# A change to a kernel

A Trainium2 kernel in raw Bass. Each change is traced through the code before it is run; then its result is given, and at the end why.

## The inputs

From the reference program:

~~~python
D_MODEL = 1024
BATCH = 1
SEQ = 256
DEPTH = 1
EPS = 1e-6
NEG_INF = -1e30
FORCE_BONUS = 1e4
NSA_HEADS = 8
NSA_KV_GROUPS = 2
NSA_HPG = NSA_HEADS // NSA_KV_GROUPS
NSA_HEAD_DIM = 64
CMP_BLOCK = 32
CMP_STRIDE = 16
CMP_HIDDEN = 128
SEL_BLOCK = 64
SEL_TOPK = 16
N_LOCAL_FORCED = 2
WINDOW = 512
SEL_Q_CHUNK = 64
Q_BLOCK = 128
MLA_HEADS = 8
MLA_Q_LORA = 256
MLA_KV_LORA = 128
MLA_NOPE_DIM = 64
MLA_ROPE_DIM = 32
MLA_V_DIM = 64
ROPE_THETA = 10000.0
PEER_HEADS = 8
PEER_N_KEYS = 128
PEER_N_EXPERTS = PEER_N_KEYS * PEER_N_KEYS
PEER_QUERY_DIM = 256
PEER_TOPK = 16
PEER_TOKEN_CHUNK = 256
NSA_Q_W = NSA_HEADS * NSA_HEAD_DIM
NSA_KV_W = NSA_KV_GROUPS * NSA_HEAD_DIM
NSA_GATE_W = 3 * NSA_HEADS
MLA_OUT_W = MLA_HEADS * MLA_V_DIM
IN_SPLITS = (NSA_Q_W, NSA_KV_W, NSA_KV_W, NSA_KV_W, NSA_KV_W, NSA_KV_W, NSA_KV_W, NSA_GATE_W,
             MLA_Q_LORA, MLA_KV_LORA, MLA_ROPE_DIM, D_MODEL, D_MODEL)
IN_WIDTH = sum(IN_SPLITS)
~~~

The reference program's inputs, by name, type and shape:

~~~text
x: float32 [1, 256, 1024]
positions: int32 [1, 256]
norm1_g: float32 [1, 1024]
w_in: float32 [1, 1024, 3768]
nsa_cmp_pos_k: float32 [1, 32, 64]
nsa_cmp_w1_k: float32 [1, 2048, 128]
nsa_cmp_w2_k: float32 [1, 128, 64]
nsa_cmp_pos_v: float32 [1, 32, 64]
nsa_cmp_w1_v: float32 [1, 2048, 128]
nsa_cmp_w2_v: float32 [1, 128, 64]
mla_q_norm_g: float32 [1, 256]
mla_kv_norm_g: float32 [1, 128]
mla_w_uq: float32 [1, 256, 768]
mla_w_ukv: float32 [1, 128, 1024]
w_branch_nsa: float32 [1, 512, 1024]
w_branch_mla: float32 [1, 512, 1024]
w_out: float32 [1, 1024, 1024]
norm2_g: float32 [1, 1024]
peer_w_query: float32 [1, 1024, 2048]
peer_sub_keys_1: float32 [1, 128, 128]
peer_sub_keys_2: float32 [1, 128, 128]
peer_expert_down: float32 [1, 16384, 1024]
peer_expert_up: float32 [1, 16384, 1024]
norm_f_g: float32 [1024]
~~~

## The kernel

This version passes the check below. Parts that the changes do not touch are left out, as marked.

~~~python
from contextlib import ExitStack
import numpy as np
import concourse.bass as bass
from concourse import mybir
F32 = mybir.dt.float32
U32 = mybir.dt.uint32
I32 = mybir.dt.int32
ALU = mybir.AluOpType
ACT = mybir.ActivationFunctionType
AXX = mybir.AxisListType.X
P = 128
DM = 1024
TOK = 256
NT = TOK // P
KC = DM // P
HD = 64
NH = 8
# ... lines 18 to 21 left out
TOP = 16
EPS = 1e-6
NEG = -1e30
LOWEST = -3e38
GELU_C = 0.044715
GELU_S = float(np.sqrt(2.0 / np.pi))
RING = 8
SLOTS = TOP
STEPS = 2 * NH
LAST = STEPS - 1
DIAGS = SLOTS
LAG = 5
PICKS = 4
ADDED = (1, 3, 5, 7, 9, 11)
# ... lines 36 to 41 stand in the diff
CHUNKS = [(C_CQ, MLA_W), (C_KCMP, 512), (C_KWIN, 280), (0, 512)] + [(C_GN + 512 * c, 512) for c in range(4)]
CHUNK_UNITS = (2, 7, 10, 14, 16, 18, 20, 22)
class Steps:
    def __init__(self, eng, sem):
        self.eng, self.sem, self.n, self.turn = eng, sem, 0, 0
    def link(self, ins):
        ins.then_inc(self.sem, 1)
        self.n += 1
        self.eng.wait_ge(self.sem, self.turn + self.n)
# ... lines 51 to 57 left out
def up_place(n):
    if n < TAIL:
        return False, n % RING, n // RING + 1
    i = n - TAIL
    turn, i = i // (2 * RING), i % (2 * RING)
    if i % 2:
        return True, i // 2, STEPS * SLOTS // RING + 1 + turn
    slot = (TAIL + i // 2) % RING
    return False, slot, (TAIL + i // 2) // RING + 1 + turn
def block_program(nc, a, out):
    ctx = ExitStack()
    with ctx:
        def sb(name, words, dt=F32):
            return ctx.enter_context(nc.sbuf_tensor(name, [P, words], dt))
        def sem(name):
            return ctx.enter_context(nc.semaphore(name))
        region_q = sb("region_q", 16384)
        region_w = sb("region_w", 16384)
# ... lines 76 to 88 left out
        banks = [ctx.enter_context(nc.psum_tensor(f"bank{i}", [P, 512], F32)) for i in range(4)]
# ... lines 90 to 92 left out
        def view(t, at, *dims):
            n = int(np.prod(dims))
            v = t[:, at:at + n]
            if len(dims) == 2:
                return v.rearrange("p (a b) -> p a b", a=dims[0])
            if len(dims) == 3:
                return v.rearrange("p (a b c) -> p a b c", a=dims[0], b=dims[1])
            return v
        xs = view(x_sb, 0, 2, 1024)
        gt = view(gates, 0, 2, 2048)
        xTv = view(xT, 0, 8, 256)
        gfb = view(xT, 0, 1024)
        oTv = view(oT, 0, 8, 256)
        win = [view(region_q, 4096 * b, 4096) for b in range(2)]
        def chunk(c):
            return win[c % 2][:, 0:8 * CHUNKS[c][1]].rearrange("p (k n) -> p k n", k=KC)
        at = [8192]
        def in_q(*dims):
            v = view(region_q, at[0], *dims)
            at[0] += int(np.prod(dims))
# ... lines 113 to 115 left out
        S_sb = [in_q(2, 256) for _ in range(2)]
        P_sb = [in_q(2, 256) for _ in range(2)]
        PT_sb = [in_q(512) for _ in range(2)]
        o_nsa = [in_q(512) for _ in range(2)]
        o_tmp = in_q(512)
# ... lines 121 to 127 stand in the diff
        at[0] = 4096
        def in_w(*dims):
            v = view(region_w, at[0], *dims)
            at[0] += int(np.prod(dims))
# ... lines 132 to 136 left out
        w1 = [in_w(16, P) for _ in range(2)]
        kvc = [in_w(256) for _ in range(2)]
        kk = [[in_w(256) for _ in range(2)] for _ in range(2)]
        blk = [in_w(16, 32) for _ in range(2)]
        mla_tok = in_w(2, MLA_W)
        ropt = [in_w(12, 16) for _ in range(2)]
        trig = in_w(2, 2, 16)
        ang = in_w(5, 32)
        pos_row = in_w(2, 16)
# ... lines 146 to 153 stand in the diff
            at[0] += int(np.prod(dims))
            return v
        qT = in_b(4, 256)
        keyT = [in_b(256) for _ in range(2)]
        val = [in_b(2, P) for _ in range(2)]
# ... lines 159 to 173 left out
        at[0] = 0
# ... lines 175 to 185 left out
        soft = [in_b(TOP) for _ in range(2)]
        hdn = in_b(TOP)
        gel = in_b(3, TOP)
        cof = [in_b(TOP) for _ in range(2)]
        diag = in_b(DIAGS, P)
        d_stat = in_b(16)
        assert at[0] <= 6400
# ... lines 193 to 197 left out
        x_in = [sem(f"x_in{t}") for t in range(2)]
        win_in = [sem(f"win_in{b}") for b in range(2)]
        win_q_in = sem("win_q_in")
# ... lines 201 to 207 stand in the diff
        rstd1, rstd_mla, rstd2, rstd3 = (sem(n) for n in ("rstd1", "rstd_mla", "rstd2", "rstd3"))
        ssq = [sem(f"ssq_x{t}") for t in range(2)]
        xn_ready = sem("xn_ready")
        xt_mm, xt_cp = sem("xt_mm"), sem("xt_cp")
        a_mm, a_cp = sem("a_mm"), sem("a_cp")
# ... lines 213 to 226 left out
        ot_mm, ot_cp = sem("ot_mm"), sem("ot_cp")
        y_mm, y_used, merged = sem("y_mm"), sem("y_used"), sem("merged")
        mg_mm, mg_cp, wo_mm, h_ready = sem("mg_mm"), sem("mg_cp"), sem("wo_mm"), sem("h_ready")
# ... lines 230 to 233 left out
        dn_in = [sem(f"dn_in{r}") for r in range(RING)]
        up_in = [sem(f"up_in{r}") for r in range(RING)]
# ... lines 236 to 242 left out
        UNITS = [(kind, t, j) for kind in ("sel", "win", "mla") for t in range(2) for j in range(4)]
        def heads(kind, j):
            return (2 * j, 2 * j + 1) if kind == "mla" else (j, 4 + j)
        def rope_quad(h):
# ... lines 247 to 258 stand in the diff
            return ((4, 5), (0, 1))[t][half]
        def xt2_bank(t, half):
            return ((4, 5), (2, 3))[t][half]
# ... lines 262 to 268 stand in the diff
            return 2 * tile_of(s) + half
        w_in = a["w_in"]
        tok_rows = [slice(t * P, (t + 1) * P) for t in range(2)]
        def normed(t, half):
            return gt[:, t, DM + half * 512:DM + (half + 1) * 512]
# ... lines 274 to 280 stand in the diff
        block = ctx.enter_context(nc.Block())
        @block.sync
        def _(sp):
            def load_chunk(c):
                c0, n = CHUNKS[c]
                if c >= 2:
                    sp.wait_ge(a_mm, CHUNK_UNITS[c - 2])
                if c != 3:
                    sp.dma_start(chunk(c), w_in[:, c0:c0 + n].rearrange("(k p) n -> p k n", p=P)).then_inc(win_in[c % 2], 16)
                    return
                pairs = chunk(c).rearrange("p k (j g c) -> p k j g c", j=4, g=2)
                for g in range(2):
                    for k in range(KC):
                        sp.dma_start(pairs[:, k, :, g, :], w_in[k * P:(k + 1) * P, 256 * g:256 * (g + 1)].rearrange(
                            "p (j c) -> p j c", j=4)).then_inc(win_q_in, 16)
            for t in range(2):
                sp.dma_start(xs[:, t, :], a["x"][tok_rows[t], :]).then_inc(x_in[t], 16)
            load_chunk(0)
            load_chunk(1)
            uq = a["w_uq"].rearrange("(k p) (h c) -> p k h c", p=P, h=NH)
            ukv = a["w_ukv"].rearrange("p (h c) -> p h c", h=NH)
            for k in range(2):
                sp.dma_start(w_uqn[:, k, :].rearrange("p (h c) -> p h c", h=NH), uq[:, k, :, 0:HD]).then_inc(mla_w_in, 16)
                sp.dma_start(w_uqp[:, k, :].rearrange("p (h c) -> p h c", h=NH), uq[:, k, :, HD:QKW]).then_inc(mla_w_in, 16)
            sp.dma_start(w_uk.rearrange("p (h c) -> p h c", h=NH), ukv[:, :, 0:HD]).then_inc(mla_w_in, 16)
            sp.dma_start(w_uv.rearrange("p (h c) -> p h c", h=NH), ukv[:, :, HD:2 * HD]).then_inc(mla_w_in, 16)
            for v, name in enumerate(("w1k", "w1v")):
                sp.dma_start(w1[v], a[name].rearrange("(l p) n -> p l n", p=P)).then_inc(cmp_w_in, 16)
            for c in range(2):
                sp.dma_start(w2kd[:, c * HD:(c + 1) * HD], a["w2k"]).then_inc(cmp_w_in, 16)
            sp.dma_start(w2v, a["w2v"]).then_inc(cmp_w_in, 16)
            load_chunk(2)
            for v in range(2):
                sp.wait_ge(a_cp, 3 + v)
                for g in range(2):
                    rows = slice(g * HD, (g + 1) * HD)
# ... lines 317 to 336 stand in the diff
                sp.wait_ge((out_ready, out_act)[half], (2, 1)[half])
                sp.dma_start(out[tok_rows[1], cols[half]], gt[:, 0, cols[half]]).then_inc(out_sem, 16)
            sp.wait_ge(out_sem, 48)
        @block.gpsimd
        def _(pool):
# ... lines 342 to 347 left out
            def rstd(dst, src, n):
                own.link(pool.tensor_scalar(out=dst, in0=src, scalar1=1.0 / n, scalar2=EPS, op0=ALU.mult, op1=ALU.add))
# ... lines 350 to 375 left out
            for t in range(2):
                for part, width in enumerate((256, 128)):
                    pool.wait_ge(ssq_mla, 2 * t + part + 1)
                    rstd(stat[:, 8 + 2 * t + part:9 + 2 * t + part], stat[:, 4 + 2 * t + part:5 + 2 * t + part], width).then_inc(rstd_mla, 1)
# ... lines 380 to 397 left out
            def rstd_h(t):
                pool.wait_ge(ssq2, 2 * t + 2)
                own.link(pool.tensor_tensor(out=stat[:, 16 + t:17 + t], in0=stat[:, 32 + 2 * t:33 + 2 * t],
                                            in1=stat[:, 33 + 2 * t:34 + 2 * t], op=ALU.add))
                rstd(stat[:, 18 + t:19 + t], stat[:, 16 + t:17 + t], DM).then_inc(rstd2, 1)
            rstd_h(0)
            def gather(row, arrived, table, k, s):
                pool.indirect_dma_start(
                    out=row, out_offset=None, in_=table,
                    in_offset=bass.IndirectOffsetOnAxis(ap=chosen[s % PICKS][:, k:k + 1], axis=0)).then_inc(arrived, 16)
            def down(n):
                s, k = n // SLOTS, n % SLOTS
                if k == 0:
# ... lines 411 to 417 stand in the diff
                if n >= TAIL + 2 * RING:
                    pool.wait_ge(up_used, n - 2 * RING + 1)
                elif low:
                    pool.wait_ge(dn_used, (STEPS - 1) * SLOTS + RING + slot + 1)
                elif n >= TAIL:
                    pool.wait_ge(up_used, TAIL - RING + (n - TAIL) // 2 + 1)
# ... lines 424 to 443 stand in the diff
                    pool.wait_ge(ssq3, 1)
                    rstd(stat[:, 26:27], stat[:, 24:25], DM).then_inc(rstd3, 1)
                up(n)
                if n + SLOTS + LAG < STEPS * SLOTS:
                    down(n + SLOTS + LAG)
            pool.wait_ge(ssq3, 2)
            own.link(pool.tensor_scalar(out=stat[:, 25:26], in0=stat[:, 29:30], scalar1=DM * EPS, scalar2=None, op0=ALU.add))
            pool.wait_ge(ssq3, 3)
            own.link(pool.tensor_scalar(out=stat[:, 27:28], in0=stat[:, 28:29], scalar1=stat[:, 25:26], scalar2=1.0 / DM,
                                        op0=ALU.add, op1=ALU.mult))
            pool.tensor_tensor(out=stat[:, 27:28], in0=stat[:, 27:28], in1=stat[:, 63:64], op=ALU.pow).then_inc(rstd3, 1)
        @block.scalar
        def _(act):
            own = Steps(act, own_act)
            def copy(out_, in_, scale=1.0):
                return act.activation(out_, in_, ACT.Copy, scale=scale)
            act.wait_ge(x_in[1], 16)
            act.activation(gt[:, 1, DM:2 * DM], xs[:, 1, :], ACT.Square, accum_out=stat[:, 1:2]).then_inc(ssq[1], 1)
# ... lines 462 to 470 left out
            def a_unit(u, dst, cols=None, scale=1.0):
                act.wait_ge(a_mm, u + 1)
                w = cols or dst.shape[-1]
                return copy(dst, banks[6 + u % 2][:, 0:w], scale)
            for t in range(2):
                a_unit(t, mla_tok[:, t, :]).then_inc(a_cp, 1)
            act.wait_ge(a_cp, 2)
# ... lines 478 to 482 left out
            a_unit(2, kvc[0]).then_inc(a_cp, 1)
            a_unit(3, kvc[1]).then_inc(a_cp, 1)
            a_unit(4, keyT[0]).then_inc(a_cp, 1)
            for t in range(2):
                a_unit(5 + t, val[0][:, t, :]).then_inc(a_cp, 1)
            a_unit(7, keyT[1]).then_inc(a_cp, 1)
            for t in range(2):
                a_unit(8 + t, val[1][:, t, :], P)
                act.activation(nsag[:, t * 24:(t + 1) * 24], banks[6 + (8 + t) % 2][:, P:P + 24], ACT.Tanh, scale=0.5).then_inc(a_cp, 1)
# ... lines 492 to 502 left out
            for j in range(4):
                a_unit(10 + j, qT[:, j, :], scale=HD ** -0.5).then_inc(a_cp, 1)
            for t, b in enumerate((1, 4)):
# ... lines 506 to 508 left out
                copy(peT[:, 2, tok_rows[t]], src[:, 2, :]).then_inc(pe_cp, 1)
            act.wait_ge(hid_u, 1)
            act.activation(cmpw[:, 2, :], cmpw[:, 1, :], ACT.Tanh, scale=GELU_S).then_inc(hid_t, 1)
            gate_tanh(act, 0)
# ... lines 513 to 517 left out
            gate_tanh(act, 1)
            done = 2
            for n, (kind, t, j) in enumerate(UNITS):
# ... lines 521 to 524 left out
                for e, h in enumerate(heads(kind, j)):
                    at_sum = (n // 4) * 8 + h
                    act.activation(P_sb[n % 2][:, e, 0:K], S_sb[n % 2][:, e, 0:K], ACT.Exp,
                                   bias=mxs[:, 4 * (n % 2) + 2 + e:4 * (n % 2) + 3 + e],
                                   accum_out=sums[:, at_sum:at_sum + 1]).then_inc(p_ready, 1)
# ... lines 530 to 536 stand in the diff
                act.wait_ge(ot_mm, b + 1)
                t, part = b % 2, b // 2
                copy(oTv[:, 4 * part:4 * part + 4, tok_rows[t]], banks[b][:, :].rearrange("p (a b) -> p a b", a=4)).then_inc(ot_cp, 1)
            def mergedT_copy(t):
# ... lines 541 to 547 stand in the diff
                    at_sum = 32 + 2 * t + half
                    act.activation(normed(t, half), xs[:, t, cols[half]], ACT.Square, accum_out=stat[:, at_sum:at_sum + 1]).then_inc(ssq2, 1)
            def normedT_copy(t):
                for half in range(2):
                    act.wait_ge(xt2_mm, 2 * t + half + 1)
                    copy(oTv[:, 4 * half:4 * half + 4, tok_rows[t]],
                         banks[xt2_bank(t, half)][:, :].rearrange("p (a b) -> p a b", a=4)).then_inc(xt2_cp, 1)
            def fill_xn(t):
                for half in range(2):
                    if t == 0:
                        act.wait_ge(xt2_cp, 2)
                    else:
                        act.wait_ge(dn_used, NH * SLOTS)
# ... lines 561 to 567 left out
            def softmax_exp(p):
                act.wait_ge(top_ready, p + 1)
                act.activation(soft[p % 2], ts_v, ACT.Exp, bias=d_stat[:, 0:1], accum_out=d_stat[:, 1:2]).then_inc(exp_ready, 1)
            def gelu_tanh(s):
                act.wait_ge(poly_ready, s + 1)
                act.activation(gel[:, 1, :], gel[:, 0, :], ACT.Tanh, scale=GELU_S).then_inc(tanh_ready, 1)
            def diagonal(k, s):
                if k == 0:
                    act.wait_ge(cof_ready, s + 1)
                if s > 0:
                    act.wait_ge(up_used, (s - 1) * SLOTS + k + 1)
                act.activation(diag[:, k, :], ident[:, :], ACT.Copy, scale=cof[s % 2][:, k:k + 1]).then_inc(diag_ready, 1)
            mergedT_copy(0)
            square_h(0)
            normedT_copy(0)
# ... lines 583 to 595 stand in the diff
                    diagonal(k, s)
                if s == 0:
                    query_copy(3)
# ... lines 599 to 602 left out
                if s == NH + 1:
                    act.wait_ge(hy_ready, 1)
                    act.activation(gt[:, 0, 0:DM], xs[:, 0, :], ACT.Square, accum_out=stat[:, 24:25]).then_inc(ssq3, 1)
                if s + 2 < STEPS:
                    softmax_exp(s + 2)
                if s + 4 < STEPS:
# ... lines 609 to 623 left out
            copy(gt[:, 0, cols[1]], gt[:, 0, cols[1]], stat[:, 27:28]).then_inc(out_act, 1)
        @block.vector
        def _(dve):
# ... lines 627 to 629 left out
            dve.tensor_tensor_reduce(out=gt[:, 0, DM:2 * DM], in0=xs[:, 0, :], in1=xs[:, 0, :], scale=1.0, scalar=0.0,
                                     op0=ALU.mult, op1=ALU.add, accum_out=stat[:, 0:1]).then_inc(ssq[0], 1)
            for t in range(2):
                dve.wait_ge(rstd1, t + 1)
                dve.tensor_scalar(out=gt[:, t, 0:DM], in0=xs[:, t, :], scalar1=stat[:, 2 + t:3 + t], scalar2=None, op0=ALU.mult).then_inc(xn_ready, 1)
# ... lines 635 to 676 left out
            for v in range(2):
                for g in range(2):
                    dve.tensor_tensor(out=blk[v][:, :, 16 * g:16 * g + 15],
                                      in0=bc(kk[v][g][:, 0:1], [[2, 16], [16, 15]]),
                                      in1=bc(pos_row[:, v, 0:1], [[1, 16], [0, 15]]), op=ALU.add).then_inc(blk_ready, 1)
# ... lines 682 to 684 left out
            for t in range(2):
# ... lines 686 to 702 left out
                dve.tensor_tensor(out=x2, in0=x2, in1=ropt[0], op=ALU.add).then_inc(own_dve, 1)
# ... lines 704 to 722 left out
            dve.wait_ge(a_cp, 10)
# ... lines 724 to 752 left out
            def combine(gi):
                kind, t, _ = UNITS[4 * gi]
# ... lines 755 to 763 left out
                dve.tensor_tensor(out=o_nsa[t], in0=o_nsa[t], in1=o_tmp, op=ALU.add).then_inc(o_done, 1)
                dve.wait_ge(o_done, gi + 1)
            N = len(UNITS)
            for n in range(N + 3):
                if 2 <= n < N + 2:
                    m = n - 2
                    w = 2 * (UNITS[m][1] + 1) * P
# ... lines 771 to 774 left out
                if n < N:
                    kind, t, j = UNITS[n]
# ... lines 777 to 780 left out
                    for e, h in enumerate(heads(kind, j)):
                        bias = maskM[:, t * P:t * P + K] if kind == "mla" else biasN[:, h, t * P:t * P + K]
                        m = 4 * (n % 2) + e
                        dve.tensor_tensor_reduce(out=S_sb[n % 2][:, e, 0:K], in0=banks[e][:, 0:K], in1=bias,
                                                 scale=1.0, scalar=LOWEST, op0=ALU.add, op1=ALU.max, accum_out=mxs[:, m:m + 1]).then_inc(own_dve, 1)
                        own.n += 1
                    dve.wait_ge(own_dve, own.n)
                    m = 4 * (n % 2)
# ... lines 789 to 801 stand in the diff
                dve.tensor_tensor(out=part, in0=part, in1=normed(t, half), op=ALU.add).then_inc(merged, 1)
            def residual(t):
                for half in range(2):
                    dve.wait_ge(wo_mm, 2 * t + half + 1)
                    part = xs[:, t, cols[half]]
                    dve.tensor_tensor(out=part, in0=part, in1=banks[wo_bank(t, half)][:, :], op=ALU.add).then_inc(h_ready, 1)
# ... lines 808 to 812 left out
            for n in range(3):
                gated(0, n)
            merge(0, 0)
            gated(0, 3)
            merge(0, 1)
# ... lines 818 to 824 stand in the diff
                yield
                own.wait()
                for values, index, src, scratch in searches:
                    own.mark(dve.match_replace(scratch, values[:, 0:8], src, LOWEST))
                for values, index, src, scratch in searches:
                    own.mark(dve.max_index(index[:, 0:8], values[:, 0:8], src))
                yield
                own.wait()
                for values, index, src, scratch in searches:
# ... lines 834 to 836 left out
                for values, index, src, scratch in searches:
                    own.mark(dve.max_index(index[:, 8:16], values[:, 8:16], scratch))
                yield
            def choose(p):
                dve.wait_ge(key_mm, p + 1)
                yield from top16(*[(top_v[:, half, :], top_i[:, half * TOP:(half + 1) * TOP],
                                    banks[7][:, half * NK:(half + 1) * NK], scrap[:, half * NK:(half + 1) * NK])
                                   for half in range(2)])
                own.wait()
                dve.tensor_copy(top_if.rearrange("p a b -> p (a b)"), top_i[:, :]).then_inc(keys_read, 1)
                own.mark(dve.tensor_tensor(out=cand.rearrange("p (a b) -> p a b", a=TOP), in0=bc(top_v[:, 0, 0:1], [[1, TOP], [0, TOP]]),
                                           in1=bc(top_v[:, 1, 0:1], [[0, TOP], [1, TOP]]), op=ALU.add))
                yield
                own.wait()
                if p > 0:
                    dve.wait_ge(exp_ready, p)
                yield from top16((ts_v, pos_i, cand, scrap2))
                own.wait()
                dve.tensor_scalar(out=d_stat[:, 0:1], in0=ts_v[:, 0:1], scalar1=-1.0, scalar2=None, op0=ALU.mult).then_inc(top_ready, 1)
                own.mark(dve.tensor_scalar(out=ab_i[:, 0:TOP], in0=pos_i[:, :], scalar1=4, scalar2=None, op0=ALU.logical_shift_right))
                own.mark(dve.tensor_scalar(out=ab_i[:, TOP:2 * TOP], in0=pos_i[:, :], scalar1=15, scalar2=None, op0=ALU.bitwise_and))
                yield
                own.wait()
                own.mark(dve.tensor_copy(ab_f.rearrange("p a b -> p (a b)"), ab_i[:, :]))
                yield
                own.wait()
                hot4 = hot.rearrange("p (h a b) -> p h a b", h=2, a=TOP)
                own.mark(dve.tensor_tensor(out=hot4, in0=bc(ab_f[:, 0, 0:1], [[TOP, 2], [1, TOP], [0, TOP]]),
                                           in1=bc(io16[:, 0:1], [[0, 2], [0, TOP], [1, TOP]]), op=ALU.is_equal))
                yield
                own.wait()
                dve.wait_ge(keys_read, p + 1)
                own.mark(dve.tensor_tensor(out=hot4, in0=hot4, in1=bc(top_if[:, 0, 0:1], [[TOP, 2], [0, TOP], [1, TOP]]), op=ALU.mult))
                yield
                own.wait()
                own.mark(dve.tensor_reduce(out=r12.rearrange("p h a -> p (h a)"), in_=hot.rearrange("p (q b) -> p q b", b=TOP), axis=AXX, op=ALU.add))
                yield
                own.wait()
                if p >= PICKS:
                    dve.wait_ge(up_used, (p - PICKS + 1) * SLOTS)
                dve.scalar_tensor_tensor(out=chosen[p % PICKS][:, :], in0=r12[:, 0, :], scalar=float(NK), in1=r12[:, 1, :],
# ... lines 878 to 883 stand in the diff
                link(dve.reciprocal(d_stat[:, 2:3], d_stat[:, 1:2]))
# ... lines 885 to 891 stand in the diff
                dve.wait_ge(dn_used, (s + 1) * SLOTS)
                link(dve.tensor_tensor(out=gel[:, 0, :], in0=hdn, in1=hdn, op=ALU.mult))
                link(dve.tensor_scalar(out=gel[:, 0, :], in0=gel[:, 0, :], scalar1=GELU_C, scalar2=1.0, op0=ALU.mult, op1=ALU.add))
                dve.tensor_tensor(out=gel[:, 0, :], in0=gel[:, 0, :], in1=hdn, op=ALU.mult).then_inc(poly_ready, 1)
                dve.wait_ge(tanh_ready, s + 1)
                link(dve.scalar_tensor_tensor(out=gel[:, 2, :], in0=gel[:, 1, :], scalar=1.0, in1=hdn, op0=ALU.add, op1=ALU.mult))
                if s >= 2:
                    dve.wait_ge(diag_ready, (s - 1) * SLOTS)
                dve.tensor_tensor(out=cof[s % 2], in0=gel[:, 2, :], in1=soft[s % 2], op=ALU.mult).then_inc(cof_ready, 1)
            def add_y(t, half):
                part = xs[:, t, cols[half]]
                return dve.tensor_tensor(out=part, in0=part, in1=banks[2 * t + half][:, :], op=ALU.add)
            def add_row(k, at=slice(0, DM)):
                arrived, count = up_landed(LAST * SLOTS + k)
                dve.wait_ge(arrived, count)
                return dve.scalar_tensor_tensor(out=xs[:, 1, at], in0=up_row(LAST * SLOTS + k, at), scalar=cof[1][:, k:k + 1],
                                                in1=xs[:, 1, at], op0=ALU.mult, op1=ALU.add)
            def norm_f(t, at=slice(0, DM)):
                dve.scalar_tensor_tensor(out=xs[:, t, at], in0=xs[:, t, at], scalar=stat[:, 26 + t:27 + t], in1=gfb[:, at],
                                         op0=ALU.mult, op1=ALU.mult).then_inc(out_ready, 1)
# ... lines 912 to 937 stand in the diff
                        dve.wait_ge(up_used, NH * SLOTS)
                        own.mark(add_y(0, 0))
                        own.mark(add_y(0, 1))
                        own.wait()
                        dve.engine_nop().then_inc(hy_ready, 1)
                    if s == NH + 4 and k == 8:
                        dve.wait_ge(gf_in, 16)
# ... lines 945 to 947 left out
                if s + 1 < STEPS:
# ... lines 949 to 954 left out
            dve.wait_ge(up_used, LAST * SLOTS + len(WEIGHED))
# ... lines 956 to 962 left out
            dve.tensor_tensor(out=gt[:, 0, cols[1]], in0=xs[:, 1, cols[1]], in1=gfb[:, cols[1]], op=ALU.mult).then_inc(hg_ready, 1)
# ... lines 964 to 969 left out
        def _(pe):
            idn = ident[:, :]
            def mm(out_, lhsT, rhs, start=True, stop=True):
                return pe.matmul(out_, lhsT, rhs, start=start, stop=stop)
# ... lines 974 to 986 left out
            def a_bank():
                u = unit[0]
                if u >= 2:
                    pe.wait_ge(a_cp, u - 1)
                unit[0] += 1
                return banks[6 + u % 2]
            def transposed(w, rows):
                b = a_bank()
                for k in range(KC):
                    last = mm(b[:, 0:TOK], rows(w[:, k, :]), xTv[:, k, :], k == 0, k == KC - 1)
                return last.then_inc(a_mm, 1)
            def by_token(w, t, c0, n):
                b = a_bank()
                for k in range(KC):
                    last = mm(b[:, 0:n], xTv[:, k, tok_rows[t]], w[:, k, c0:c0 + n], k == 0, k == KC - 1)
                return last.then_inc(a_mm, 1)
            def arrived(c):
                pe.wait_ge(win_in[c % 2], 16 * (c // 2 + (0 if c % 2 and c > 3 else 1)))
            gate_done = [0]
            def gate_step(upto):
# ... lines 1007 to 1018 stand in the diff
            arrived(0)
            for t in range(2):
                pe.wait_ge(xt_cp, 2 * t + 2)
                by_token(chunk(0), t, 0, MLA_W)
            arrived(1)
            for b in range(3):
                transposed(chunk(1), lambda w, b=b: w[:, b * P:(b + 1) * P])
            for t in range(2):
                by_token(chunk(1), t, 384, P)
# ... lines 1028 to 1032 left out
            arrived(2)
            transposed(chunk(2), lambda w: w[:, 0:P])
            for t in range(2):
                by_token(chunk(2), t, P, P + 24)
# ... lines 1037 to 1057 left out
            for t, b in enumerate((3, 0)):
# ... lines 1059 to 1062 left out
                mm(banks[b][:, :], mlaT[:, 2, tok_rows[t]], w_uv).then_inc(j_mm, 1)
            pe.wait_ge(win_q_in, 16 * 2 * KC)
# ... lines 1065 to 1085 left out
            mm(banks[2][:, 0:32], w2kd, cmpw[:, 4, 0:32]).then_inc(kc_mm, 1)
            mm(banks[2][:, 64:128], hvrep, w2v).then_inc(kc_mm, 1)
# ... lines 1088 to 1109 left out
            for t in range(2):
                pe.wait_ge(ptc_cp, t + 1)
                mm(banks[4 + t][:, :], PTc[:, t * P:(t + 1) * P], VBD).then_inc(oc_mm, 1)
            def scores(n):
# ... lines 1114 to 1124 left out
                if rope_part:
                    for e, h in enumerate(heads(kind, j)):
                        at_ = 32 * rope_quad(h)
# ... lines 1128 to 1131 left out
            def turn(n):
# ... lines 1133 to 1138 left out
                for e in range(2):
                    for c in range(t + 1):
                        at_ = (e * (t + 1) + c) * P
                        last = tr(banks[2 + n % 2][:, at_:at_ + P], P_sb[n % 2][:, e, c * P:(c + 1) * P])
                last.then_inc(pt_mm, 1)
            def values(n):
# ... lines 1145 to 1152 left out
                for e, h in enumerate(heads(kind, j)):
                    for c in range(t + 1):
                        at_ = (e * (t + 1) + c) * P
# ... lines 1156 to 1168 left out
            pe.wait_ge(a_cp, 14)
# ... lines 1170 to 1189 left out
            def branch(t, n):
                part, half = n // 2, n % 2
                pe.wait_ge(ot_cp, 2 * part + t + 1)
                for k in range(4):
                    last = mm(banks[y_bank(t, n)][:, :], oTv[:, 4 * part + k, tok_rows[t]],
                              (wbn, wbm)[part][:, k, half * 512:(half + 1) * 512], k == 0, k == 3)
                last.then_inc(y_mm, 1)
            def mergedT(t):
                for half in range(2):
                    pe.wait_ge(merged, 2 * t + half + 1)
                    for k in range(4):
                        last = tr(banks[mg_bank(t, half)][:, k * P:(k + 1) * P], gt[:, t, (4 * half + k) * P:(4 * half + k + 1) * P])
                    last.then_inc(mg_mm, 1)
            def w_out(t):
                pe.wait_ge(mg_cp, 2 * t + 2)
                for half in range(2):
                    for k in range(KC):
                        last = mm(banks[wo_bank(t, half)][:, :], xTv[:, k, tok_rows[t]], wo[:, k, half * 512:(half + 1) * 512], k == 0, k == KC - 1)
                    last.then_inc(wo_mm, 1)
            def normedT(t):
                for half in range(2):
                    pe.wait_ge(xt2_ready, 2 * t + half + 1)
                    for k in range(4):
                        last = tr(banks[xt2_bank(t, half)][:, k * P:(k + 1) * P],
                                  gt[:, t, DM + (4 * half + k) * P:DM + (4 * half + k + 1) * P])
                    last.then_inc(xt2_mm, 1)
            def query(p):
# ... lines 1217 to 1224 stand in the diff
                if p > 0:
                    pe.wait_ge(qt_cp, p)
                for half in range(2):
                    last = tr(banks[6][:, 256 + half * P:256 + (half + 1) * P], q_tok[:, half * P:(half + 1) * P])
                last.then_inc(qt_mm, 1)
            def key_scores(p):
                pe.wait_ge(qt_cp, p + 1)
                if p > 0:
                    pe.wait_ge(keys_read, p)
                for half in range(2):
                    last = mm(banks[7][:, half * P:(half + 1) * P], q_T[:, half * P:(half + 1) * P], skT[:, half * P:(half + 1) * P])
                last.then_inc(key_mm, 1)
            def weigh(k, s, start=False, stop=(), nth=None):
                pe.wait_ge(diag_ready, s * SLOTS + (k if nth is None else nth) + 1)
                n = s * SLOTS + k
                arrived, count = up_landed(n)
                pe.wait_ge(arrived, count)
                for half in range(2):
                    last = mm(banks[expert_bank(s, half)][:, :], diag[:, k, :], up_row(n, cols[half]), start, half in stop)
                last.then_inc(up_used, 1)
            def weigh_half(k, nth, stop):
                pe.wait_ge(diag_ready, LAST * SLOTS + nth + 1)
                n = LAST * SLOTS + k
                arrived, count = up_landed(n)
                pe.wait_ge(arrived, count)
# ... lines 1250 to 1256 stand in the diff
            for n in range(1, 4):
                branch(0, n)
# ... lines 1259 to 1283 stand in the diff
                    weigh(k, s, start=k == 0 and s % NH == 0, stop=(0, 1) if k == SLOTS - 1 and s == NH - 1 else ())
                    if s == 0 and k == 1:
                        query(3)
                    if s == 0 and k == 2:
                        queryT(3)
                    if s == 0 and k == 3:
                        key_scores(3)
# ... lines 1291 to 1294 left out
                    if s + 4 < STEPS:
                        if k == 5:
                            query(s + 4)
                        if k == 6:
                            queryT(s + 4)
                        if k == 12:
                            key_scores(s + 4)
# ... lines 1302 to 1327 left out
~~~

## The check

Each version is built for the chip and then run in the instruction-level simulator with its race detector on. The run must end, and the outputs must be finite and agree with the reference within bounds. A version can fail by a data race, a semaphore race, a deadlock, NaN or inf, wrong values, a read of memory that it has not written, or a refusal by the build. The simulator fills memory that was never written with NaN and refuses most reads of bytes that still belong to an earlier tile. The race detector takes semaphore waits and drains, with what follows from them, as order. Queue order serves between TensorE's matmuls and transposes, except in the row-tile case below; on another engine it does not order a compute instruction's write after an earlier compute instruction's read, whatever the distance. It also counts as data races, when nothing orders them, two engines on one PSUM bank and 32-partition quadrant, reads included; two matmuls from different row tiles of one tiling mode into one bank and quadrant; and two Pool instructions in which different Q7 cores both read or both write the same 16 partitions, the cores being counted from each operand's start partition. A wait on an engine's compute instruction covers its earlier compute instructions. Most reads of SBUF or PSUM bytes last written under another tensor's name are refused, padding included.

## Change 1, to the kernel above

~~~diff
--- before.py
+++ after.py
@@ -36,6 +36,7 @@
 HALVED = (13, 14, 15)
 WEIGHED = [k for k in range(SLOTS) if k not in ADDED + HALVED]
 TAIL = STEPS * SLOTS - SLOTS - LAG
+HEAD = SLOTS + LAG - RING
 C_KCMP, C_VCMP, C_KSEL, C_VSEL, C_KWIN, C_VWIN, C_GATE, C_CQ, C_GN = (
     512, 640, 768, 896, 1024, 1152, 1280, 1304, 1720)
 MLA_W = 416
@@ -121,7 +122,8 @@
         sk_in = o_tmp[:, 0:256]
         Sc = o_tmp[:, 256:512]
         assert at[0] <= 16384
-        wq = view(region_q, 0, KC, 2048)
+        wq01 = view(region_q, 8192, KC, 512)
+        wq23 = view(region_q, 4096, KC, 512)
         wbn = view(region_w, 0, 4, 1024)
         wbm = view(region_w, 4096, 4, 1024)
         wo = view(region_w, 8192, KC, 1024)
@@ -146,8 +148,9 @@
         w2kd, w2v, hvrep = sb("w2kd", P)[:, :], sb("w2v", HD)[:, :], sb("hvrep", P)[:, :]
         cmpw = view(sb("cmpw", 320), 0, 5, 64)
         assert at[0] <= 16384
-        ring_dn = view(region_w, 0, RING, 1024)
-        ring_up = view(region_w, 8192, RING, 1024)
+        wq47 = view(region_w, 8192, KC, 1024)
+        ring_dn = [view(region_q, 12288 + 1024 * r, 1024) for r in range(4)] + [view(region_q, 1024 * r, 1024) for r in range(4)]
+        ring_up = view(region_w, 0, RING, 1024)
         at[0] = 0
         def in_b(*dims):
             v = view(pool_bd, at[0], *dims)
@@ -201,7 +204,8 @@
         g1_in = sem("g1_in")
         vec_in, mla_w_in, cmp_w_in, g2_in, sk_sem, pos_in = (sem(n) for n in (
             "vec_in", "mla_w_in", "cmp_w_in", "g2_in", "sk_sem", "pos_in"))
-        wbn_in, wbm_in, wo_in, wq_in, gf_in = (sem(n) for n in ("wbn_in", "wbm_in", "wo_in", "wq_in", "gf_in"))
+        wbn_in, wbm_in, wo_in, gf_in = (sem(n) for n in ("wbn_in", "wbm_in", "wo_in", "gf_in"))
+        wq01_in, wq23_in, wq47_in = (sem(n) for n in ("wq01_in", "wq23_in", "wq47_in"))
         kk_in = sem("kk_in")
         id_ready, mask_ready, const_ready = sem("id_ready"), sem("mask_ready"), sem("const_ready")
         sk_mm, sk_cp = sem("sk_mm"), sem("sk_cp")
@@ -247,12 +251,16 @@
             return 2 * (h % 2) + h // 2 % 2
         GATE_MM = 4 * NT * KC
         GATE_HID, GATE_CMP, GATE_PRE = 11, 18, 20
+        GATES = ((0, 0), (0, 1), (1, 0), (1, 1), (2, 0), (3, 0), (2, 1), (3, 1))
+        GATE_EARLY = 6 * KC
         def gate_upto(n):
-            return min(GATE_MM, GATE_PRE + (GATE_MM - GATE_PRE) * (n + 1) // (len(UNITS) + 1))
+            return min(GATE_EARLY, GATE_PRE + (GATE_EARLY - GATE_PRE) * (n + 1) // (len(UNITS) + 1))
+        def gate_bank(v):
+            return 6 + v % 2 if v < 6 else v - 6
         def gate_tanh(act, v):
-            c, t = v // 2, v % 2
+            c, t = GATES[v]
             act.wait_ge(a_mm, 14 + v + 1)
-            act.activation(gt[:, t, 512 * c:512 * (c + 1)], banks[6 + v % 2][:, :], ACT.Tanh, scale=0.5).then_inc(a_cp, 1)
+            act.activation(gt[:, t, 512 * c:512 * (c + 1)], banks[gate_bank(v)][:, :], ACT.Tanh, scale=0.5).then_inc(a_cp, 1)
         def view_trig_in(v):
             return v[:, 3:5, :].rearrange("p c (t f) -> p c t f", t=2)
         def mg_bank(t, half):
@@ -262,7 +270,7 @@
         def wo_bank(t, half):
             return 2 + half
         def y_bank(t, n):
-            return ((4, 6, 7, 5), (0, 1, 2, 3))[t][n]
+            return ((4, 0, 1, 5), (0, 1, 2, 3))[t][n]
         def tile_of(s):
             return s // NH
         def expert_bank(s, half):
@@ -274,7 +282,7 @@
         cols = [slice(half * 512, (half + 1) * 512) for half in range(2)]
         def up_row(n, at=slice(0, DM)):
             low, slot, _ = up_place(n)
-            return (ring_dn if low else ring_up)[:, slot, at]
+            return ring_dn[slot][:, at] if low else ring_up[:, slot, at]
         def up_landed(n):
             low, slot, count = up_place(n)
             return (dn_in if low else up_in)[slot], 16 * count
@@ -317,20 +325,25 @@
                     sp.dma_start(kk[v][g][0:HD, :], kvc[v][rows, :]).then_inc(kk_in, 16)
                     sp.dma_start(kk[v][g][HD:P, 0:TOK - 1], kvc[v][rows, 1:TOK]).then_inc(kk_in, 16)
             load_chunk(3)
-            for c in range(4, 8):
-                load_chunk(c)
-                if c == 5:
-                    sp.dma_start(wbn, a["wb_nsa"].rearrange("(k p) n -> p k n", p=P)).then_inc(wbn_in, 16)
+            load_chunk(4)
+            load_chunk(5)
+            sp.dma_start(wbn, a["wb_nsa"].rearrange("(k p) n -> p k n", p=P)).then_inc(wbn_in, 16)
             sp.wait_ge(pe_cp, 2)
             sp.wait_ge(vbd_ready, 1)
             sp.wait_ge(kc_cp, 1)
             sp.dma_start(wbm, a["wb_mla"].rearrange("(k p) n -> p k n", p=P)).then_inc(wbm_in, 16)
+            load_chunk(6)
             sp.dma_start(wo, a["w_out"].rearrange("(k p) n -> p k n", p=P)).then_inc(wo_in, 16)
+            load_chunk(7)
+            def query_columns(first, heads):
+                return a["w_query"][:, first * 256:(first + heads) * 256].rearrange("(k p) n -> p k n", p=P)
             sp.wait_ge(ot_cp, 4)
+            sp.dma_start(wq01, query_columns(0, 2)).then_inc(wq01_in, 16)
             sp.wait_ge(a_mm, CHUNK_UNITS[-1])
-            sp.dma_start(wq, a["w_query"].rearrange("(k p) n -> p k n", p=P)).then_inc(wq_in, 16)
+            sp.dma_start(wq23, query_columns(2, 2)).then_inc(wq23_in, 16)
             sp.wait_ge(wo_mm, 4)
             sp.dma_start(gfb, a["norm_f_g"].rearrange("(o n) -> o n", o=1).broadcast_to([P, DM])).then_inc(gf_in, 16)
+            sp.dma_start(wq47, query_columns(4, 4)).then_inc(wq47_in, 16)
             sp.wait_ge(out_ready, 1)
             sp.dma_start(out[tok_rows[0], :], xs[:, 0, :]).then_inc(out_sem, 16)
             for half in range(2):
@@ -411,7 +424,7 @@
                     pool.wait_ge(chosen_ready, s + 1)
                 if n >= RING:
                     pool.wait_ge(dn_used, n - RING + 1)
-                gather(ring_dn[:, k % RING, :], dn_in[k % RING], a["expert_down"], k, s)
+                gather(ring_dn[k % RING], dn_in[k % RING], a["expert_down"], k, s)
             def up(n):
                 s, k = n // SLOTS, n % SLOTS
                 low, slot, turn = up_place(n)
@@ -424,20 +437,22 @@
                 elif n >= RING:
                     pool.wait_ge(up_used, n - RING + 1)
                 gather(up_row(n), up_landed(n)[0], a["expert_up"], k, s)
-            pool.wait_ge(y_mm, 6)
-            for n in range(SLOTS):
+            pool.wait_ge(ot_cp, 4)
+            for n in range(RING):
+                if n == RING // 2:
+                    pool.wait_ge(a_mm, CHUNK_UNITS[-2])
+                down(n)
+            done = RING
+            for n in range(HEAD):
+                if n == 0:
+                    pool.wait_ge(y_mm, 6)
                 if n == RING // 2:
                     pool.wait_ge(y_mm, 8)
-                down(n)
-            pool.wait_ge(wo_mm, 4)
-            for n in range(LAG):
                 up(n)
-                down(SLOTS + n)
-            for n in range(LAG, 2 * LAG):
-                up(n)
-                down(SLOTS + 2 * n - LAG)
-                down(SLOTS + 2 * n - LAG + 1)
-            for n in range(2 * LAG, STEPS * SLOTS):
+                down(done)
+                down(done + 1)
+                done += 2
+            for n in range(HEAD, STEPS * SLOTS):
                 if n == SLOTS:
                     rstd_h(1)
                 if n == 10 * SLOTS:
@@ -530,7 +545,7 @@
                 while KC * (done + 1) <= gate_upto(n - 1):
                     gate_tanh(act, done)
                     done += 1
-            while done < 8:
+            while done < 6:
                 gate_tanh(act, done)
                 done += 1
             for b in range(4):
@@ -541,7 +556,7 @@
                 for half in range(2):
                     act.wait_ge(mg_mm, 2 * t + half + 1)
                     copy(xTv[:, 4 * half:4 * half + 4, tok_rows[t]],
-                         banks[mg_bank(t, half)][:, :].rearrange("p (a b) -> p a b", a=4)).then_inc(mg_cp, 1)
+                         banks[mg_bank(t, half)][:, :].rearrange("p (a b) -> p a b", a=4), 0.5).then_inc(mg_cp, 1)
             def square_h(t):
                 for half in range(2):
                     act.wait_ge(h_ready, 2 * t + half + 1)
@@ -583,13 +598,15 @@
             query_copy(0)
             queryT_copy(0)
             fill_xn(0)
-            softmax_exp(0)
             query_copy(1)
             queryT_copy(1)
-            mergedT_copy(1)
+            gate_tanh(act, 6)
+            softmax_exp(0)
+            gate_tanh(act, 7)
             softmax_exp(1)
             query_copy(2)
             queryT_copy(2)
+            mergedT_copy(1)
             gelu_tanh(0)
             for s in range(LAST):
                 for k in range(SLOTS):
@@ -789,13 +806,12 @@
                     dve.tensor_scalar(out=mxs[:, m + 2:m + 4], in0=mxs[:, m:m + 2], scalar1=-1.0, scalar2=None, op0=ALU.mult).then_inc(s_max, 1)
                 if n >= 6 and (n - 6) % 4 == 0:
                     combine((n - 6) // 4)
-            dve.wait_ge(a_cp, 22)
-            for t in range(2):
-                link(dve.tensor_scalar(out=gt[:, t, :], in0=gt[:, t, :], scalar1=0.5, scalar2=0.5, op0=ALU.mult, op1=ALU.add))
             def gated(t, n):
+                dve.wait_ge(a_cp, 14 + GATES.index((n, t)) + 1)
                 dve.wait_ge(y_mm, 4 * t + n + 1)
                 part = gt[:, t, n * 512:(n + 1) * 512]
-                dve.tensor_tensor(out=part, in0=part, in1=banks[y_bank(t, n)][:, :], op=ALU.mult).then_inc(y_used, 1)
+                dve.scalar_tensor_tensor(out=part, in0=part, scalar=1.0, in1=banks[y_bank(t, n)][:, :], op0=ALU.add,
+                                         op1=ALU.mult).then_inc(y_used, 1)
             def merge(t, half):
                 dve.wait_ge(y_used, 4 * t + half + 3)
                 part = gt[:, t, cols[half]]
@@ -818,7 +834,6 @@
             dve.wait_ge(g2_in, 16)
             residual(0)
             norm2(0)
-            gated(1, 0)
             def top16(*searches):
                 for values, index, src, scratch in searches:
                     own.mark(dve.max(values[:, 0:8], src))
@@ -878,6 +893,7 @@
                                          op0=ALU.mult, op1=ALU.add).then_inc(chosen_ready, 1)
                 yield
             CHOOSE_TURNS = 15
+            EARLY_TURNS = 7
             AHEAD = 7
             def softmax(p):
                 dve.wait_ge(exp_ready, p + 1)
@@ -885,7 +901,7 @@
                 link(dve.tensor_scalar(out=soft[p % 2], in0=soft[p % 2], scalar1=d_stat[:, 2:3], scalar2=0.5, op0=ALU.mult, op1=ALU.mult))
             def dot(k, s):
                 dve.wait_ge(dn_in[k % RING], (2 * s + k // RING + 1) * 16)
-                row = ring_dn[:, k % RING, :]
+                row = ring_dn[k % RING]
                 dve.tensor_tensor_reduce(out=row, in0=xn_ps[:, :], in1=row, scale=1.0, scalar=0.0,
                                          op0=ALU.mult, op1=ALU.add, accum_out=hdn[:, k:k + 1]).then_inc(dn_used, 1)
             def coefficients(s):
@@ -912,26 +928,29 @@
             for _ in choose(0):
                 pass
             softmax(0)
-            for n in range(1, 4):
-                gated(1, n)
-            for half in range(2):
-                merge(1, half)
-            picking = None
+            picking = choose(1)
+            for _ in range(EARLY_TURNS):
+                next(picking)
             for s in range(STEPS):
                 if tile_of(s) != tile_of(s - 1) or s == 0:
                     dve.wait_ge(xn_in, 2 * tile_of(s) + 2)
-                if s < 2:
-                    picking = choose(s + 1)
+                if s == 1:
+                    picking = choose(2)
                 for k in range(SLOTS):
                     dot(k, s)
                     if s >= 2 and k == SLOTS - AHEAD:
                         picking = choose(s + 2) if s + 2 < STEPS else None
                     if s == 1 and k == SLOTS - AHEAD:
                         picking = choose(3)
-                    if picking is not None and (s > 0 or k > 0):
+                    if picking is not None:
                         next(picking, None)
-                        if s < 2 and k < CHOOSE_TURNS // 2 + 2 - s:
+                        if s < 2 and k < CHOOSE_TURNS // 2 + 1:
                             next(picking, None)
+                    if s == 0 and k == 9:
+                        for n in range(4):
+                            gated(1, n)
+                        for half in range(2):
+                            merge(1, half)
                     if s == 2 and k == 8:
                         norm2(1)
                     if s == NH + 1 and k == 8:
@@ -1007,12 +1026,12 @@
                 while gate_done[0] < upto:
                     m = gate_done[0]
                     v, k = m // KC, m % KC
-                    c, t = v // 2, v % 2
+                    c, t = GATES[v]
                     if k == 0:
                         if t == 0:
                             arrived(4 + c)
                         a_bank()
-                    last = mm(banks[6 + v % 2][:, :], xTv[:, k, tok_rows[t]], chunk(4 + c)[:, k, :], k == 0, k == KC - 1)
+                    last = mm(banks[gate_bank(v)][:, :], xTv[:, k, tok_rows[t]], chunk(4 + c)[:, k, :], k == 0, k == KC - 1)
                     if k == KC - 1:
                         last.then_inc(a_mm, 1)
                     gate_done[0] += 1
@@ -1217,8 +1236,11 @@
                 t, head = tile_of(p), p % NH
                 if p > 0:
                     pe.wait_ge(q_cp, p)
+                w, first, arrived = ((wq01, 0, wq01_in), (wq23, 2, wq23_in), (wq47, 4, wq47_in), (wq47, 4, wq47_in))[head // 2]
+                pe.wait_ge(arrived, 16)
+                at_ = (head - first) * 256
                 for k in range(KC):
-                    last = mm(banks[6][:, 0:256], oTv[:, k, tok_rows[t]], wq[:, k, head * 256:(head + 1) * 256], k == 0, k == KC - 1)
+                    last = mm(banks[6][:, 0:256], oTv[:, k, tok_rows[t]], w[:, k, at_:at_ + 256], k == 0, k == KC - 1)
                 last.then_inc(q_mm, 1)
             def queryT(p):
                 pe.wait_ge(q_cp, p + 1)
@@ -1250,7 +1272,6 @@
                 return mm(banks[expert_bank(LAST, 0)][:, :], diag[:, k, :], up_row(n, cols[0]), False, stop)
             pe.wait_ge(wbn_in, 16)
             pe.wait_ge(wbm_in, 16)
-            pe.wait_ge(a_cp, 22)
             branch(0, 0)
             pe.wait_ge(pt_cp, N)
             outputT(3)
@@ -1259,25 +1280,32 @@
             mergedT(0)
             pe.wait_ge(wo_in, 16)
             w_out(0)
-            branch(1, 0)
+            gate_step(GATE_EARLY + 4)
             normedT(0)
+            gate_step(GATE_EARLY + 5)
             pe.wait_ge(xt2_cp, 2)
-            pe.wait_ge(wq_in, 16)
             query(0)
+            gate_step(GATE_EARLY + 6)
             queryT(0)
+            gate_step(GATE_EARLY + 7)
             key_scores(0)
+            query(1)
+            gate_step(GATE_EARLY + 8)
+            queryT(1)
+            gate_step(GATE_EARLY + 9)
+            key_scores(1)
+            gate_step(GATE_MM)
             pe.wait_ge(h_ready, 2)
-            for n in range(1, 4):
+            for n in range(4):
+                if n < 2:
+                    pe.wait_ge(a_cp, 21 + n)
                 branch(1, n)
-            query(1)
-            queryT(1)
-            mergedT(1)
-            key_scores(1)
-            pe.wait_ge(y_used, 8)
-            w_out(1)
             query(2)
             queryT(2)
             key_scores(2)
+            mergedT(1)
+            pe.wait_ge(y_used, 8)
+            w_out(1)
             pe.wait_ge(mg_cp, 4)
             for s in range(LAST):
                 for k in range(SLOTS):
~~~

### Trace

1. The diff, in order.
- Constant: HEAD = 16+5-8 = 13.
- region_q and region_w are re-laid:
  - wq01 at region_q 8192..12287, wq23 at region_q 4096..8191, wq47 at region_w 8192..16383.
  - ring_dn rows 0-3 at region_q 12288..16383, rows 4-7 at region_q 0..4095.
  - ring_up at region_w 0..8191.
- Semaphores: wq_in becomes wq01_in, wq23_in and wq47_in.
- GATES reorders the gate units; GATE_EARLY = 48; gate_bank puts v=6 and v=7 in banks 0 and 1.
- y_bank for t=0 becomes (4,0,1,5). up_row indexes a list.
- sync: wbm between chunks 5 and 6, wo between chunks 6 and 7; wq01, wq23 and wq47 loaded apart.
- Pool: first down gathers after ot_cp 4, rows 4-7 after a `CHUNK_UNITS[-2]` wait; new ramp over HEAD.
- ScalarE: tanh 6 and 7 moved late; scale 0.5 in mergedT_copy; mergedT_copy(1) moved.
- VectorE: affine pass dropped, gated uses (tanh+1)*y; gated(1,·) and merge(1,·) run inside s=0; choose(1) starts early.
- TensorE: gate order and banks, query operand, last gate matmuls spread between query steps.

2. Gate arithmetic. Formerly 0.5·tanh+0.5 multiplied y. Now (tanh+1)·y is formed and both merged halves are summed, so the result is twice the old one; `a=4), 0.5)` in mergedT_copy halves it. gated waits `14 + GATES.index((n, t)) + 1`: (2,0) is index 4, a_cp 19; (3,1) is index 7, a_cp 22. ScalarE runs tanh v in the order 0..7, so the counts agree.

3. Banks 0 and 1. branch(0,1) in bank 0 waits ot_cp 1 (the copy out of bank 0); branch(0,2) in bank 1 waits ot_cp 3, beyond bank 1's copy. Gate v=6 writes bank 0 at `gate_step(GATE_EARLY + 4)`, after w_out(0). w_out(0) follows mergedT(0), which waited merged 2, hence gated(0,·). branch(1,0) overwrites bank 0 only after `pe.wait_ge(a_cp, 21 + n)` = 21, tanh 6; branch(1,1) waits 22, tanh 7. Banks 2 and 3 are covered by h_ready 2. v=4 and v=5 in banks 6 and 7 are read by ScalarE before its ot_cp copies, hence before the query matmuls behind xt2_cp 2. The banks close.

4. Window loads. load_chunk(6) waits CHUNK_UNITS[4] = 16: units v=0,1 (a_mm 15, 16) were chunk 4. load_chunk(7) waits 18: v=2,3 were chunk 5. Both fit the new order. But chunk 6 (c=2) is now read by v=4 and v=6, and chunk 7 (c=3) by v=5 and v=7. So chunk 6 is finished at a_mm 14+7 = 21, chunk 7 at 22. wq23 over win[1] waits `CHUNK_UNITS[-1]` = 22, which is right.

5. ring_dn rows 4-7 over win[0]. Pool code: `if n == RING // 2: pool.wait_ge(a_mm, CHUNK_UNITS[-2])`. CHUNK_UNITS[-2] is 20. At a_mm 20 the units v=0..5 are done; v=6, the second reader of chunk 6, is not. Does another wait cover it?
- down(0) also waits chosen_ready 1, from the end of choose(0), which waits key_mm 1 from key_scores(0).
- TensorE order: gate_step(52) issues m=48..51, then normedT, m=52, query(0), m=53, queryT(0), m=54, key_scores(0), query(1), then `gate_step(GATE_EARLY + 8)` issues m=55.
- So key_mm 1 covers m=48..54 (k=0..6 of v=6), and not m=55, which is k=7 of v=6.

6. Bytes of m=55. It reads `chunk(4 + c)[:, k, :]` with c=2, k=7: win[0] words 3584..4095 of region_q. down(7) writes ring_dn[7] = view(region_q, 1024*3, 1024), words 3072..4095. They overlap in 3584..4095.

7. Is there any indirect order from m=55 to down(7)? The only printed consumers of a_mm 21 are gate_tanh(6) and the sync wait for 22. gate_tanh(6) precedes softmax_exp(0) on ScalarE, so exp_ready 1 would carry it. VectorE waits exp_ready 1 in softmax(0), but that follows choose(0), whose last instruction already incremented chosen_ready. Inside choose(0) the exp_ready wait is guarded by `if p > 0`. down(4..7) has n < RING, so no dn_used wait applies. The earlier Pool waits, rstd_h(0)'s ssq2 2 and ot_cp 4, are also before m=55. Nothing orders the gather's write after the matmul's read. The choose(0) sequence is long, so the values may well survive, but the detector goes by order, not by time. The Trainium skill's overview says that engines run in parallel and only semaphores order them, which makes this a real hazard.

8. Remaining places, briefly.
- wq01 after ot_cp 4: the work areas under it (`biasN`, `maskM`, `S_sb`) are consumed before those copies.
- wq47 over wo waits wo_mm 4.
- ring_up rows 0-3 over wbn: y_mm 6 is branch(1,1), the last reader of wbn. Rows 4-7 over wbm: y_mm 8.
- up(0) reaches `pool.wait_ge(y_mm, 6)` after eight downs.
- VectorE does dots 0-9 before gated(1,·). down(8) and down(9) follow up(0), which needs only branch(1,1), which needs a_cp 22 and h_ready 2.
- tanh 7 waits behind softmax_exp(0), fed by choose(0). softmax_exp(1) needs top_ready 2; choose(1) stops after seven turns, and its eighth, with top_ready, comes after dot(0,0).
- mergedT(1) waits merged 4, after dot 9. No cycle appears.

9. Ramp count: done starts at 8 and gains 2 in each of 13 trips, reaching 34. The steady loop starts at n=13 with down(13+21) = down(34). The ramp closes.

10. Weighing. No build refusal, deadlock or wrong arithmetic was found. The one fault is the a_mm wait of 20, where the last reader of chunk 6 counts 21. The down gather into ring row 7 is unordered with gate matmul m=55 on every schedule, by the printed waits. The forecast is a data race on region_q between that gather and TensorE's read.

Verdict before the run: it fails with a data race (chance of passing: 4 in 100).

### Result

The version failed with a data race.

~~~text
RaceCondition: Single-core race (core 0)
WRITE(region_q) without proper synchronization with prior op READ(region_q) which is PE instruction #562, but this WRITE is only synchronized with PE instructions through #553. The current op is SDMA packets on SWDGE queue 0 (qPoolDynamic) engines 0,1,2,3,4,5,6,7,8,9,10,11,12,13,14,15 (#9 on engine 0).
Prior Instruction I-6025 :  PE Matmult out=[dt.float32@bank0_set:[[512, 128], [1, 512]]] in=[dt.float32@region_q_set+3584:[[16384, 128], [1, 512]], dt.float32@xT_set+1920:[[2048, 128], [1, 128]]] start_tensor_calc=False stop_tensor_calc=True tile_size=(128, 128) tile_position=(0, 0)  update:S[a_mm]++1
Current Instruction I-403 :  PL DMACopy out=[dt.float32@region_q_set+3072:[[16384, 128], [1, 1024]]] in=[dt.float32@in_expert_down_set:[[1024, 16384], [1, 1024]], dt.uint32@chosen0_set+7:[[16, 128], [1, 1]], R[Pool_last_index_401]] queue=qPoolDynamic mode=Copy oob_is_err=True cce_op=AluOpType.bypass single_packet=False ant_dge_precooked=False  update:S[dn_in7]+=16
~~~

## Why change 1 failed

Another version passed the same check. Against the failing version:

~~~diff
--- before.py
+++ after.py
@@ -41,7 +41,7 @@
     512, 640, 768, 896, 1024, 1152, 1280, 1304, 1720)
 MLA_W = 416
 CHUNKS = [(C_CQ, MLA_W), (C_KCMP, 512), (C_KWIN, 280), (0, 512)] + [(C_GN + 512 * c, 512) for c in range(4)]
-CHUNK_UNITS = (2, 7, 10, 14, 16, 18, 20, 22)
+CHUNK_UNITS = (2, 7, 10, 14, 16, 18, 21, 22)
 class Steps:
     def __init__(self, eng, sem):
         self.eng, self.sem, self.n, self.turn = eng, sem, 0, 0
~~~

The change reorders the gate units. With `GATES`, the second reader of chunk 6 is v=6 (c=2, t=1), and the wait in `gate_tanh`, `a_mm, 14 + v + 1`, puts its end at a_mm 21; in the old order v=4 and v=5 ended chunk 6 at 20. `CHUNK_UNITS` still holds 20 there, and the new Pool line `pool.wait_ge(a_mm, CHUNK_UNITS[-2])` uses it before ring rows 4-7 are gathered over win[0].

The matmul named is m=55: k=7, region_q 3584..4095, xT 7*256+128=1920. I-403 is down(7), words 3072..4095. The gather also needs chosen_ready, which follows key_scores(0). On TensorE, query(1)'s eight matmuls and then m=55 come after that. This fits "synchronized ... through #553" and #562, nine later. No printed wait joins m=55 to the gather.

The repair's 21 removes it: m=55 carries that increment, at completion. In the printed code entry -2 is used only by this Pool wait. It is a cure.

The deciding rule comes from the message and the Trainium skill's overview: engines run in parallel and only semaphores order them. A chip is exposed too: the gather could overwrite weights not yet read. That it would on a given run is not run.

The trace in hindsight. Steps 4 to 6 decided it: chunk 6 ends at a_mm 21, the wait is for 20, and m=55 overlaps down(7) in words 3584..4095, as the message prints.

One detail in step 7 is false: "The only printed consumers of a_mm 21 are gate_tanh(6) and the sync wait for 22". gate_tanh(7) also waits for a_mm 22. It gives Pool no order before down(7), so the finding stands.

Step 8 is also wrong that the eighth turn of choose(1) holds top_ready. Each `top16` takes four turns, which agrees with `CHOOSE_TURNS = 15`, so `top_ready` falls in the tenth turn; turns eight and nine follow the dot at k=0, and the tenth follows the dot at k=1. That dot needs only one of the first eight gathers, so the finding of no cycle stands. The ramp (8+26=34) and the stop after seven early turns recount correctly. Step 8's claim that the work areas under wq01 are consumed before the copies rests partly on left-out lines. The passing version changes only the one constant, so its pass confirms for the simulator what step 8 concluded about deadlock and the other overlays. The trace named no second fault.

To carry over. When a change reorders the units that read a buffer, recompute each count at which that buffer is free, constants kept from the old order included, and then check every wait that uses them before an overwrite.
